# Four-layer modulated transformer trunk with three attention kinds and gated FFN

A Trainium2 kernel in Tile, and a series of changes to it. Each change is traced through the code, then its result is given.

The kernel runs four layers over 256 tokens held transposed in eight `xT` tiles, each layer being one of three attention kinds and a gated feed-forward, each after a modulated norm. One list `events` fixes the order in which weight chunks and `ada` chunks are loaded on the sync queue into five `raw` slots; `prep` turns a weight chunk into a `hi` and `lo` pair on ScalarE and VectorE, or reduces an `ada` chunk into columns of `mods` on VectorE. Each product with a weight chunk is three TensorE matmuls over the `hi` and `lo` halves into PSUM banks, which ScalarE and VectorE empty. Data dependencies between tiles are tracked and synchronised automatically, and a tile waits for a free slot of its tag. Manual edges written by `follow` only order activation-table preloads against the activations that use them.

## The inputs

The reference program's inputs, by name, type and shape:

~~~text
x: float32 [1, 256, 1024]
c: float32 [1, 1024]
ada_w: float32 [4, 1024, 6144]
ada_b: float32 [4, 6144]
norm_gain: float32 [4, 2, 1024]
ffn_w_gate: float32 [4, 1024, 2816]
ffn_w_up: float32 [4, 1024, 2816]
ffn_w_down: float32 [4, 2816, 1024]
sb_w_in: float32 [2, 1024, 3072]
sb_w_out: float32 [2, 1024, 1024]
moba_w_in: float32 [1, 1024, 3072]
moba_qk_gain: float32 [1, 2, 64]
moba_w_out: float32 [1, 1024, 1024]
swa_w_in: float32 [1, 1024, 1280]
swa_qk_gain: float32 [1, 2, 64]
swa_sinks: float32 [1, 16]
swa_w_out: float32 [1, 1024, 1024]
~~~

## The kernel

This version passes the check below.

~~~python
from contextlib import ExitStack
import numpy as np
import concourse.bass as bass
import concourse.tile as tile
from concourse import mybir
from concourse._compat import with_exitstack
F32 = mybir.dt.float32
F32R = mybir.dt.float32r
BF16 = mybir.dt.bfloat16
AF = mybir.ActivationFunctionType
ALU = mybir.AluOpType
AX = mybir.AxisListType
PSUM = bass.MemoryType.PSUM
P = 128
D = 1024
S = 256
KT = D // P
DEPTH = 4
NH = 16
HD = 64
DFF = 2816
FT = DFF // P
EPS = 1e-6
CH = 2048
NEG = -1.0e30
QK_SCALE = HD ** -0.5
LOG_EXP = "natural_log_exp_and_others"
SILU = "silu_and_others"
MIX = [i % 3 for i in range(DEPTH)]
MOD_ORDER = (
    [(c, k) for k in range(KT) for c in (1, 0)]
    + [(2, k) for k in range(KT)]
    + [(c, k) for k in range(KT) for c in (4, 3)]
    + [(5, k) for k in range(KT)]
)
def n_chunks(kind):
    return {0: 4 + 8 + 4, 1: 4 + 8 + 4, 2: 4 + 1 + 4}[kind] + FT + FT // 2
@with_exitstack
def trunk(ctx: ExitStack, tc, wst, ada, xin, cin, adab, gain, qkg, sinks, ropec, consts, scanreset, maskb, out, depth=DEPTH):
    nc = tc.nc
    sb = lambda name, bufs: ctx.enter_context(tc.tile_pool(name=name, bufs=bufs))
    cpool = sb("const", 1)
    rawp = sb("raw", 5)
    hip = sb("whi", 3)
    lop = sb("wlo", 3)
    xpool = sb("x", 1)
    hpool = sb("h", 1)
    apool = sb("act", 22)
    opool = sb("tmp", 2)
    small = sb("small", 2)
    pp = ctx.enter_context(tc.tile_pool(name="ps", bufs=1, space=PSUM))
    PBUFS = {"pj": 1, "wo": 2, "z": 2, "at": 2, "o": 1}
    def ptile(tag):
        return pp.tile([P, 512], F32, tag=tag, name=f"ps_{tag}", bufs=PBUFS[tag])
    def atile(dt, name):
        return apool.tile([P, 512], dt, tag="act", name=name)
    total_w = sum(n_chunks(MIX[l]) for l in range(depth))
    layer_w = [n_chunks(MIX[l]) for l in range(depth)]
    N_ADA = len(MOD_ORDER) // 2
    events = []
    w = 0
    for l in range(depth):
        queue = [("a", 0, i) for i in range(N_ADA)] if l == 0 else []
        queue += [("a", l + 1, i) for i in range(N_ADA)] if l + 1 < depth else []
        n_att = layer_w[l] - FT - FT // 2
        for i in range(layer_w[l]):
            if l == 0 and i < 4:
                take, before = 2, True
            elif i < n_att:
                take, before = (1 if l == 0 or i % 3 == 2 else 0), False
            else:
                take, before = -(-len(queue) // (layer_w[l] - i)), False
            ads, queue = queue[:take], queue[take:]
            events += ads + [("w", w)] if before else [("w", w)] + ads
            w += 1
        assert not queue
    w_event = {e[1]: n for n, e in enumerate(events) if e[0] == "w"}
    a_event = {(e[1], e[2]): n for n, e in enumerate(events) if e[0] == "a"}
    raws = {}
    split = {}
    mods = {}
    state = {"dma": 0, "prep": 0}
    cact = cpool.tile([P, D], F32, name="cact")
    adab_sb = cpool.tile([P, DEPTH * 48], F32, name="adab")
    gain_sb = cpool.tile([P, DEPTH * 2 * KT], F32, name="gain")
    def issue(n):
        while state["dma"] <= min(n, len(events) - 1):
            e = events[state["dma"]]
            t = rawp.tile([P, CH], F32, tag="raw", name="raw")
            src = wst[e[1]] if e[0] == "w" else ada[e[1] * N_ADA + e[2]]
            nc.sync.dma_start(t, src)
            raws[state["dma"]] = t
            state["dma"] += 1
    def mod_at(l, c, k):
        i = MOD_ORDER.index((c, k))
        if not (l == 0 and i < 2 * KT):
            i = MOD_ORDER.index((c, KT - 1))
        prep(a_event[(l, i // 2)])
        return mod_col(l, c, k)
    def mod_col(l, c, k):
        return mods[l][:, c * KT + k : c * KT + k + 1]
    def ada_chunk(l, i, raw):
        if l not in mods:
            mods[l] = small.tile([P, 48], F32, tag="mod", name="mod")
        m = mods[l]
        for j in range(2):
            c, k = MOD_ORDER[2 * i + j]
            nc.vector.scalar_tensor_tensor(
                raw[:, j * D : (j + 1) * D], raw[:, j * D : (j + 1) * D], 1.0, cact,
                ALU.mult, ALU.mult, accum_out=mod_col(l, c, k),
            )
        cks = [MOD_ORDER[2 * i], MOD_ORDER[2 * i + 1]]
        if l == 0 and i < KT:
            todo = [(c, k, 1) for c, k in cks]
        elif cks[1][1] == KT - 1:
            todo = [(c, 0, KT) for c in sorted({c for c, _ in cks})]
        else:
            todo = []
        for c, k, n in todo:
            sl = slice(c * KT + k, c * KT + k + n)
            bsl = slice(l * 48 + sl.start, l * 48 + sl.stop)
            nc.vector.tensor_add(m[:, sl], m[:, sl], adab_sb[:, bsl])
            if c in (1, 4):
                g0 = (l * 2 + (c == 4)) * KT + k
                nc.vector.scalar_tensor_tensor(
                    m[:, sl], m[:, sl], 1.0, gain_sb[:, g0 : g0 + n], ALU.add, ALU.mult
                )
    def prep(n):
        n = min(n, len(events) - 1)
        while state["prep"] <= n:
            i = state["prep"]
            issue(i)
            e, raw = events[i], raws.pop(i)
            if e[0] == "a":
                ada_chunk(e[1], e[2], raw)
            else:
                hi = hip.tile([P, CH], F32R, tag="hi", name="hi")
                lo = lop.tile([P, CH], F32R, tag="lo", name="lo")
                H = CH // 2
                for j in range(2):
                    cols = slice(j * H, (j + 1) * H)
                    nc.scalar.copy(hi[:, cols], raw[:, cols])
                    nc.vector.tensor_sub(lo[:, cols], raw[:, cols], hi[:, cols].bitcast(F32))
                split[e[1]] = (hi, lo)
            state["prep"] += 1
            issue(i + 4)
    def need(wi, ahead=2):
        prep(w_event[min(wi + ahead, total_w - 1)])
        return split[wi]
    issue(0)
    craw = rawp.tile([P, CH], F32, tag="raw", name="raw")
    nc.sync.dma_start(craw[:, :D], cin.to_broadcast([P, D]))
    xT = []
    for k in range(KT):
        t = xpool.tile([P, S], F32, name=f"x{k}")
        nc.sync.dma_start(t, xin[k])
        xT.append(t)
    nc.sync.dma_start(adab_sb, adab)
    nc.sync.dma_start(gain_sb, gain)
    con = cpool.tile([P, 3 * P], F32, name="con")
    nc.sync.dma_start(con, consts)
    ident, mean_w, strict_T = (con[:, i * P : (i + 1) * P] for i in range(3))
    scan_reset_sb = cpool.tile([P, 384], F32, name="scanreset")
    nc.sync.dma_start(scan_reset_sb, scanreset)
    nc.sync.dma_start(craw[:, D : D + S], maskb)
    identb = cpool.tile([P, P], BF16, name="identb")
    nc.vector.tensor_copy(identb, ident)
    window_b = cpool.tile([P, S], BF16, name="windowb")
    nc.vector.tensor_copy(window_b, craw[:, D : D + S])
    causal_b = window_b[:, 0:P]
    eps_t = cpool.tile([P, 1], F32, name="eps")
    nc.vector.memset(eps_t, EPS)
    sink_sb = cpool.tile([P, NH], F32, name="sinks")
    nc.sync.dma_start(sink_sb, sinks.to_broadcast([P, NH]))
    tables = {"users": [nc.scalar.activation(cact, craw[:, :D], AF.Silu)], "load": None}
    def follow(a, b):
        tc.add_manual_dep(
            b.ins, a.ins.name,
            mybir.DependencyInfo(mybir.DependencyClass.NoSync, mybir.DependencyReason.DATA),
            reason="table set order",
        )
    def table_set(name):
        tables["load"] = nc.scalar.preload_act_table_set(name)
        for u in tables["users"]:
            follow(u, tables["load"])
        tables["users"] = []
    def uses_table(ins):
        if tables["load"] is not None:
            follow(tables["load"], ins)
        tables["users"].append(ins)
        return ins
    acc = {}
    def sumsq(k):
        sq = opool.tile([P, S], F32, tag="sq", name="sq")
        nc.scalar.activation(sq, xT[k], AF.Square)
        if k == 0:
            acc["t"] = sq
        elif k < KT - 1:
            a = opool.tile([P, S], F32, tag="sqa", name="sqa")
            nc.vector.tensor_add(a, acc["t"], sq)
            acc["t"] = a
        if k == KT - 2:
            acc["p"] = ptile("at")
            nc.tensor.matmul(acc["p"][:, :S], mean_w, acc["t"], start=True, stop=False)
        if k == KT - 1:
            nc.tensor.matmul(acc["p"][:, :S], mean_w, sq, start=False, stop=True)
    def norm(l, sub):
        c_scale, c_shift = (1, 0) if sub == 0 else (4, 3)
        rstd = opool.tile([P, S], F32, tag="rstd", name="rstd")
        if sub == 0:
            table_set(LOG_EXP)
        uses_table(nc.scalar.activation(rstd, acc["p"][:, :S], AF.Ln, bias=eps_t))
        uses_table(nc.scalar.activation(rstd, rstd, AF.Exp, scale=-0.5))
        if sub == 1:
            table_set(SILU)
        hh, hl = [], []
        for k in range(KT):
            t = opool.tile([P, S], F32, tag="ht", name="ht")
            nc.vector.scalar_tensor_tensor(t, xT[k], mod_at(l, c_scale, k), rstd, ALU.mult, ALU.mult)
            hi = hpool.tile([P, S], F32R, tag=f"hh{k}", name="hh")
            lo = hpool.tile([P, S], F32R, tag=f"hl{k}", name="hl")
            nc.scalar.activation(hi, t, AF.Identity, bias=mod_at(l, c_shift, k))
            nc.vector.scalar_tensor_tensor(
                lo, t, mod_at(l, c_shift, k), hi.bitcast(F32), ALU.add, ALU.subtract
            )
            hh.append(hi)
            hl.append(lo)
        return hh, hl
    def mm3(ps, whi, wlo, ahi, alo, start, stop):
        nc.tensor.matmul(ps, whi, ahi, start=start, stop=False, skip_group_check=True)
        nc.tensor.matmul(ps, whi, alo, start=False, stop=False, skip_group_check=True)
        nc.tensor.matmul(ps, wlo, ahi, start=False, stop=stop, skip_group_check=True)
    def tt3(ps, hhi, hlo, whi, wlo, start, stop):
        nc.tensor.matmul(ps, hhi, whi, start=start, stop=False, skip_group_check=True)
        nc.tensor.matmul(ps, hhi, wlo, start=False, stop=False, skip_group_check=True)
        nc.tensor.matmul(ps, hlo, whi, start=False, stop=stop, skip_group_check=True)
    def residual(l, c_gate, dt, ps):
        nc.vector.scalar_tensor_tensor(xT[dt], ps, mod_at(l, c_gate, dt), xT[dt], ALU.mult, ALU.add)
        sumsq(dt)
    def wide_proj(wbase, hh, hl):
        ps = [[ptile("pj"), ptile("wo")], [ptile("wo"), ptile("z")]]
        for c in range(4):
            whi, wlo = need(wbase + c)
            for kk in range(2):
                k = 2 * c + kk
                for j in range(2):
                    tok = slice(j * P, (j + 1) * P)
                    for n in range(2):
                        cols = slice(kk * D + n * 512, kk * D + (n + 1) * 512)
                        tt3(ps[j][n], hh[k][:, tok], hl[k][:, tok], whi[:, cols], wlo[:, cols], k == 0, k == KT - 1)
        return ps
    def half_proj(wbase, hh, hl):
        ps = [ptile("wo"), ptile("wo")]
        for c in range(2):
            whi, wlo = need(wbase + c)
            for kk in range(4):
                k = 4 * c + kk
                cols = slice(kk * 512, (kk + 1) * 512)
                for j in range(2):
                    tok = slice(j * P, (j + 1) * P)
                    tt3(ps[j], hh[k][:, tok], hl[k][:, tok], whi[:, cols], wlo[:, cols], k == 0, k == KT - 1)
        return ps
    def evac_v(ps):
        v = [[None, None], [None, None]]
        for j in range(2):
            for n in range(2):
                v[j][n] = atile(F32, "v")
                nc.scalar.copy(v[j][n], ps[j][n])
        return v
    def v_of(v, j, h):
        return v[j][h // 8][:, (h % 8) * HD : (h % 8 + 1) * HD]
    oT = {}
    def apply_v(pair, a_tiles, vf, masked):
        po = ptile("o")
        ats = []
        for hh_ in range(2):
            a = a_tiles[hh_]
            pt = ptile("at")
            for b in range(3):
                blk = slice(b * P, (b + 1) * P)
                nc.tensor.transpose(pt[:, blk], a[:, blk], ident)
            at = opool.tile([P, 384], F32, tag="aT", name="aT", bufs=3)
            if masked:
                src = pt[:, 0:384].rearrange("p (b t) -> p b t", t=P)[:, 0::2, :]
                dst = at[:, 0:384].rearrange("p (b t) -> p b t", t=P)[:, 0::2, :]
                nc.vector.tensor_mul(dst, src, strict_T.unsqueeze(1).to_broadcast([P, 2, P]))
                nc.scalar.copy(at[:, P : 2 * P], pt[:, P : 2 * P])
            else:
                nc.scalar.copy(at, pt[:, :384])
            ats.append(at)
        for hh_ in range(2):
            h = 2 * pair + hh_
            rows = slice(hh_ * HD, (hh_ + 1) * HD)
            at = ats[hh_]
            nc.tensor.matmul(po[rows, 0:S], vf(1, h), at[:, P : 3 * P], start=True, stop=False, skip_group_check=True)
            nc.tensor.matmul(po[rows, 0:P], vf(0, h), at[:, 0:P], start=False, stop=True, skip_group_check=True)
        if pair % 2 == 0:
            oT["hi", pair // 2] = atile(F32R, "oth")
            oT["lo", pair // 2] = atile(F32R, "otl")
        cols = slice((pair % 2) * S, (pair % 2 + 1) * S)
        hi, lo = oT["hi", pair // 2][:, cols], oT["lo", pair // 2][:, cols]
        nc.scalar.copy(hi, po[:, :S])
        nc.vector.tensor_sub(lo, po[:, :S], hi.bitcast(F32))
    def o_of(part, k):
        return oT[part, k // 2][:, (k % 2) * S : (k % 2 + 1) * S]
    def out_proj_part(wbase, banks, ks, chunks):
        for k in ks:
            for c in chunks:
                whi, wlo = need(wbase + c)
                for j in range(2):
                    cols = slice(k * S + j * P, k * S + (j + 1) * P)
                    reg = banks[c][:, j * S : (j + 1) * S]
                    mm3(reg, whi[:, cols], wlo[:, cols], o_of("hi", k), o_of("lo", k), k == 0 and j == 0, k == KT - 1)
    def out_proj(l, wbase, last_step):
        banks = {0: ptile("wo"), 1: ptile("wo")}
        out_proj_part(wbase, banks, range(KT - 1), (0, 1))
        last_step()
        out_proj_part(wbase, banks, (KT - 1,), (0, 1))
        for c in (0, 1):
            for j in range(2):
                residual(l, 2, 2 * c + j, banks[c][:, j * S : (j + 1) * S])
        for c in (2, 3):
            bank = ptile("wo")
            whi, wlo = need(wbase + c)
            for j in range(2):
                for k in range(KT):
                    cols = slice(k * S + j * P, k * S + (j + 1) * P)
                    mm3(bank[:, j * S : (j + 1) * S], whi[:, cols], wlo[:, cols], o_of("hi", k), o_of("lo", k), k == 0, k == KT - 1)
                residual(l, 2, 2 * c + j, bank[:, j * S : (j + 1) * S])
    def scores(ps, q, k, rows, mask=None):
        m = mask is not None
        nc.tensor.matmul(ps[:, 0:S], q[rows, 0:P], k[rows, 0:S], start=True, stop=not m, skip_group_check=True)
        nc.tensor.matmul(ps[:, S : S + P], q[rows, P:S], k[rows, P:S], start=False, stop=not m, skip_group_check=True)
        if m:
            nc.tensor.matmul(ps[:, 0 : mask.shape[1]], identb, mask, start=False, stop=True, skip_group_check=True)
            nc.tensor.matmul(ps[:, S : S + P], identb, causal_b, start=False, stop=True, skip_group_check=True)
    def sb_layer(l, wbase, hh, hl):
        v = evac_v(wide_proj(wbase, hh, hl))
        qk = {}
        at = {}
        def proj(p):
            whi, wlo = need(wbase + 4 + p)
            ps = ptile("pj")
            for j in range(2):
                for k in range(KT):
                    cols = slice(k * S + j * P, k * S + (j + 1) * P)
                    mm3(ps[:, j * S : (j + 1) * S], whi[:, cols], wlo[:, cols], hh[k], hl[k], k == 0, k == KT - 1)
            q = opool.tile([P, S], F32, tag="qT", name="qT")
            kk = opool.tile([P, S], F32, tag="kT", name="kT")
            nc.scalar.activation(q, ps[:, 0:S], AF.Copy, scale=QK_SCALE)
            nc.scalar.copy(kk, ps[:, S : 2 * S])
            qk[p] = (q, kk)
        def weights(p):
            q, kk = qk.pop(p)
            tiles = []
            for hd in range(2):
                z = ptile("z")
                scores(z, q, kk, slice(hd * HD, (hd + 1) * HD))
                zz = z[:, 0:384]
                e = opool.tile([P, 384], F32, tag="e", name="e", bufs=3)
                nc.scalar.activation(e, zz, AF.Abs)
                nc.scalar.activation(e, e, AF.Exp, scale=-1.0)
                nc.scalar.activation(e, e, AF.Ln, bias=1.0)
                nc.vector.scalar_tensor_tensor(e, zz, 0.0, e, ALU.max, ALU.add)
                a = opool.tile([P, 384], F32, tag="a", name="a", bufs=4)
                nc.vector.tensor_tensor_scan(a, scan_reset_sb, e, 0.0, ALU.mult, ALU.add)
                nc.vector.tensor_sub(a, zz, a)
                nc.scalar.activation(a, a, AF.Exp)
                tiles.append(a)
            at[p] = tiles
        def finish(p):
            apply_v(p, at.pop(p), lambda j, h: v_of(v, j, h), True)
        for p in range(8):
            proj(p)
            if p >= 2:
                finish(p - 2)
            if p >= 1:
                weights(p - 1)
        weights(7)
        finish(6)
        out_proj(l, wbase + 12, lambda: finish(7))
    def rope_tables(which):
        gt = opool.tile([P, 2, HD], F32, tag="qkg", name="qkg", bufs=1)
        nc.sync.dma_start(gt, qkg[which].unsqueeze(0).to_broadcast([P, 2, HD]))
        rc = opool.tile([P, 2, 2, HD], F32, tag="ropec", name="ropec", bufs=1)
        nc.sync.dma_start(rc, ropec)
        tab = opool.tile([P, 2, 2, 2, HD], F32, tag="ropet", name="ropet", bufs=1)
        hf = HD // 2
        for qk in range(2):
            g = gt[:, qk, :]
            for j in range(2):
                nc.vector.tensor_mul(tab[:, j, qk, 0, :], rc[:, j, 0, :], g)
                nc.vector.tensor_mul(tab[:, j, qk, 1, 0:hf], rc[:, j, 1, 0:hf], g[:, hf:HD])
                nc.vector.tensor_mul(tab[:, j, qk, 1, hf:HD], rc[:, j, 1, hf:HD], g[:, 0:hf])
        return tab
    def rope(src, n, tab, j, qk, rstd):
        hf = HD // 2
        s3 = src.rearrange("p (h d) -> p h d", d=HD)
        sq = opool.tile([P, 512], F32, tag="rsq", name="rsq")
        sq3 = sq[:, : n * HD].rearrange("p (h d) -> p h d", d=HD)
        nc.scalar.activation(sq[:, : n * HD], src, AF.Square)
        ss = small.tile([P, 8], F32, tag="ss", name="ss")
        nc.vector.tensor_reduce(ss[:, :n], sq3, AX.X, ALU.add)
        y = atile(F32, "roped")
        y3 = y[:, : n * HD].rearrange("p (h d) -> p h d", d=HD)
        cos = tab[:, j, qk, 0, :].unsqueeze(1).to_broadcast([P, n, HD])
        nc.vector.tensor_mul(y3, s3, cos)
        for f in range(2):
            a, b = slice(f * hf, (f + 1) * hf), slice((1 - f) * hf, (2 - f) * hf)
            sn = tab[:, j, qk, 1, a].unsqueeze(1).to_broadcast([P, n, hf])
            nc.vector.tensor_mul(sq3[:, :, a], s3[:, :, b], sn)
        nc.vector.tensor_add(y3, y3, sq3)
        t = small.tile([P, 8], F32, tag="rst", name="rst")
        nc.vector.tensor_scalar(ss[:, :n], ss[:, :n], 1.0 / HD, EPS, ALU.mult, ALU.add)
        nc.scalar.activation(t[:, :n], ss[:, :n], AF.Ln)
        nc.scalar.activation(t[:, :n], t[:, :n], AF.Exp, scale=-0.5)
        u = small.tile([P, 8], F32, tag="rsu", name="rsu")
        nc.vector.tensor_mul(u[:, :n], ss[:, :n], t[:, :n])
        nc.vector.scalar_tensor_tensor(u[:, :n], u[:, :n], -0.5, t[:, :n], ALU.mult, ALU.mult)
        nc.vector.scalar_tensor_tensor(rstd, u[:, :n], 1.5, t[:, :n], ALU.add, ALU.mult)
        return y
    def softmax(p, q, kk, rows_k, qscale, mask, sink):
        tiles = []
        for hd in range(2):
            h = 2 * p + hd
            rows = slice(hd * HD, (hd + 1) * HD)
            z = ptile("z")
            scores(z, q, kk, rows, mask)
            mx = small.tile([P, 2], F32, tag="mx", name="mx")
            nc.vector.tensor_reduce(mx[:, 0:1], z[:, 0:S], AX.X, ALU.max)
            nc.vector.tensor_reduce(mx[:, 1:2], z[:, S : S + P], AX.X, ALU.max)
            sc = qscale[:, :, h]
            nb = small.tile([P, 2], F32, tag="nb", name="nb")
            es = None
            if sink is None:
                nc.vector.scalar_tensor_tensor(nb, mx, -1.0, sc, ALU.mult, ALU.mult)
            else:
                nc.vector.tensor_mul(mx, mx, sc)
                nc.vector.tensor_scalar(nb, mx, sink[:, h : h + 1], -1.0, ALU.max, ALU.mult)
                es = small.tile([P, 2], F32, tag="es", name="es")
                nc.scalar.activation(es, nb, AF.Exp, bias=sink[:, h : h + 1])
            a = opool.tile([P, 384], F32, tag="a", name="a", bufs=4)
            sm = small.tile([P, 2], F32, tag="sm", name="sm")
            nc.scalar.activation(a[:, 0:S], z[:, 0:S], AF.Exp, scale=sc[:, 0:1], bias=nb[:, 0:1], accum_out=sm[:, 0:1])
            nc.scalar.activation(a[:, S : S + P], z[:, S : S + P], AF.Exp, scale=sc[:, 1:2], bias=nb[:, 1:2], accum_out=sm[:, 1:2])
            if es is not None:
                nc.vector.tensor_add(sm, sm, es)
            nc.vector.reciprocal(sm, sm)
            nc.vector.tensor_scalar_mul(a[:, 0:S], a[:, 0:S], sm[:, 0:1])
            nc.vector.tensor_scalar_mul(a[:, S : S + P], a[:, S : S + P], sm[:, 1:2])
            tiles.append(a)
        return tiles
    def transposed(srcs):
        pt = ptile("at")
        for i, s in enumerate(srcs):
            nc.tensor.transpose(pt[:, i * P : (i + 1) * P], s, ident)
        return pt
    def moba_layer(l, wbase, hh, hl):
        tab = rope_tables(0)
        v = evac_v(wide_proj(wbase, hh, hl))
        qs = small.tile([P, 2, NH], F32, tag="qscale", name="qscale")
        q, k = {}, {}
        def proj_q(n):
            ps = half_proj(wbase + 4 + 4 * n, hh, hl)
            for j in range(2):
                r = small.tile([P, 8], F32, tag="rq", name="rq")
                q[j, n] = rope(ps[j], 8, tab, j, 0, r)
                nc.vector.tensor_scalar_mul(qs[:, j, 8 * n : 8 * n + 8], r, QK_SCALE)
        def proj_k(n):
            ps = half_proj(wbase + 6 + 4 * n, hh, hl)
            for j in range(2):
                r = small.tile([P, 8], F32, tag="rk", name="rk")
                y = rope(ps[j], 8, tab, j, 1, r)
                y3 = y.rearrange("p (h d) -> p h d", d=HD)
                nc.vector.tensor_mul(y3, y3, r.unsqueeze(2).to_broadcast([P, 8, HD]))
                k[j, n] = y
        at = {}
        def weights(p):
            n, cols = p // 4, slice((p % 4) * P, (p % 4 + 1) * P)
            pt = transposed([q[0, n][:, cols], q[1, n][:, cols], k[0, n][:, cols], k[1, n][:, cols]])
            qk = opool.tile([P, 512], F32, tag="qkT", name="qkT")
            nc.vector.tensor_copy(qk, pt)
            at[p] = softmax(p, qk[:, 0:S], qk[:, S : 2 * S], None, qs, causal_b, None)
        def finish(p):
            apply_v(p, at.pop(p), lambda j, h: v_of(v, j, h), False)
        proj_q(0)
        proj_k(0)
        proj_q(1)
        weights(0)
        weights(1)
        finish(0)
        proj_k(1)
        for p in range(2, 8):
            weights(p)
            finish(p - 1)
        out_proj(l, wbase + 12, lambda: finish(7))
    def swa_layer(l, wbase, hh, hl):
        tab = rope_tables(1)
        ps = wide_proj(wbase, hh, hl)
        qs = small.tile([P, 2, NH], F32, tag="qscale", name="qscale")
        q = {}
        whi, wlo = need(wbase + 4)
        pkv = [ptile("z"), ptile("at")]
        for k in range(KT):
            cols = slice(k * S, (k + 1) * S)
            for j in range(2):
                tok = slice(j * P, (j + 1) * P)
                tt3(pkv[j][:, :S], hh[k][:, tok], hl[k][:, tok], whi[:, cols], wlo[:, cols], k == 0, k == KT - 1)
        for n in range(2):
            for j in range(2):
                r = small.tile([P, 8], F32, tag="rq", name="rq")
                q[j, n] = rope(ps[j][n], 8, tab, j, 0, r)
                nc.vector.tensor_scalar_mul(qs[:, j, 8 * n : 8 * n + 8], r, QK_SCALE)
        vt = atile(F32, "vkv")
        kd = []
        for j in range(2):
            nc.scalar.copy(vt[:, j * P : (j + 1) * P], pkv[j][:, P:S])
            r = small.tile([P, 8], F32, tag="rk", name="rk")
            y = rope(pkv[j][:, 0:P], 2, tab, j, 1, r[:, 0:2])
            y3 = y[:, 0:P].rearrange("p (h d) -> p h d", d=HD)
            d = atile(F32, "kdup")
            d4 = d[:, 0:S].rearrange("p (h c d) -> p h c d", h=2, d=HD)
            for c in range(2):
                nc.vector.tensor_mul(d4[:, :, c, :], y3, r[:, 0:2].unsqueeze(2).to_broadcast([P, 2, HD]))
            kd.append(d)
        pt = transposed([kd[0][:, 0:P], kd[1][:, 0:P], kd[0][:, P:S], kd[1][:, P:S]])
        kT = atile(F32, "kTdup")
        nc.vector.tensor_copy(kT, pt)
        at = {}
        def weights(p):
            n, cols = p // 4, slice((p % 4) * P, (p % 4 + 1) * P)
            pt = transposed([q[0, n][:, cols], q[1, n][:, cols]])
            qT = opool.tile([P, S], F32, tag="qT", name="qT")
            nc.vector.tensor_copy(qT, pt[:, :S])
            kk = kT[:, (p // 4) * S : (p // 4 + 1) * S]
            at[p] = softmax(p, qT, kk, None, qs, window_b, sink_sb)
        def finish(p):
            apply_v(p, at.pop(p), lambda j, h: vt[:, j * P + (h // 8) * HD : j * P + (h // 8 + 1) * HD], False)
        weights(0)
        for p in range(1, 8):
            weights(p)
            finish(p - 1)
        out_proj(l, wbase + 5, lambda: finish(7))
    def ffn(l, wbase, hh, hl):
        ahi = [atile(F32R, "ahi") for _ in range(FT // 2)]
        alo = [atile(F32R, "alo") for _ in range(FT // 2)]
        tags = ["pj", "z", "z", "at"]
        def evac(f, ps):
            cols = slice((f % 2) * S, (f % 2 + 1) * S)
            hi, lo = ahi[f // 2][:, cols], alo[f // 2][:, cols]
            s = opool.tile([P, S], F32, tag="silu", name="silu")
            uses_table(nc.scalar.activation(s, ps[:, 0:S], AF.Silu))
            nc.vector.tensor_mul(s, s, ps[:, S : 2 * S])
            nc.scalar.copy(hi, s)
            nc.vector.tensor_sub(lo, s, hi.bitcast(F32))
        banks = [ptile(tags[0]), ptile(tags[1])]
        ws = [need(wbase), need(wbase + 1, 1)]
        for k in range(KT):
            for c in range(2):
                for j in range(2):
                    cols = slice(k * S + j * P, k * S + (j + 1) * P)
                    mm3(banks[c][:, j * S : (j + 1) * S], ws[c][0][:, cols], ws[c][1][:, cols], hh[k], hl[k], k == 0 and j == 0, k == KT - 1)
        for c in range(2):
            evac(c, banks[c])
        for f in range(2, FT):
            whi, wlo = need(wbase + f)
            ps = ptile(tags[f % 4])
            for j in range(2):
                for k in range(KT):
                    cols = slice(k * S + j * P, k * S + (j + 1) * P)
                    mm3(ps[:, j * S : (j + 1) * S], whi[:, cols], wlo[:, cols], hh[k], hl[k], k == 0, k == KT - 1)
            evac(f, ps)
        for dt in range(KT):
            ps = ptile("wo")
            for k in range(FT):
                i = dt * FT + k
                whi, wlo = need(wbase + FT + i // 16)
                cols = slice((i % 16) * P, (i % 16 + 1) * P)
                half = slice((k % 2) * S, (k % 2 + 1) * S)
                mm3(ps[:, :S], whi[:, cols], wlo[:, cols], ahi[k // 2][:, half], alo[k // 2][:, half], k == 0, k == FT - 1)
            if l + 1 < depth:
                residual(l, 5, dt, ps[:, :S])
            else:
                nc.vector.scalar_tensor_tensor(xT[dt], ps[:, :S], mod_at(l, 5, dt), xT[dt], ALU.mult, ALU.add)
                nc.sync.dma_start(out[dt], xT[dt])
    for k in range(KT):
        sumsq(k)
    prep(3)
    wbase = 0
    for l in range(depth):
        hh, hl = norm(l, 0)
        (sb_layer, moba_layer, swa_layer)[MIX[l]](l, wbase, hh, hl)
        wbase += layer_w[l] - FT - FT // 2
        hh, hl = norm(l, 1)
        ffn(l, wbase, hh, hl)
        wbase += FT + FT // 2
def _k_major(w, ks):
    n = w.shape[1]
    t = w.reshape(-1, ks, P, n).transpose(0, 2, 1, 3)
    return t.reshape(t.shape[0], P, ks * n)
def _weights(inp, depth=DEPTH):
    out = []
    for l in range(depth):
        kind, j = l % 3, l // 3
        if kind == 0:
            w = inp["sb_w_in"][j]
            out += list(_k_major(w[:, 2 * D :], 2))
            for p in range(8):
                cols = np.r_[p * P : (p + 1) * P, D + p * P : D + (p + 1) * P]
                out += list(_k_major(w[:, cols], KT))
            wo = inp["sb_w_out"][j]
        elif kind == 1:
            w = inp["moba_w_in"][j]
            out += list(_k_major(w[:, 2 * D :], 2))
            for n in range(2):
                for b in range(2):
                    c0 = b * D + n * 512
                    out += list(_k_major(w[:, c0 : c0 + 512], 4))
            wo = inp["moba_w_out"][j]
        else:
            w = inp["swa_w_in"][j]
            out += list(_k_major(w[:, :D], 2))
            out += list(_k_major(w[:, D:], KT))
            wo = inp["swa_w_out"][j]
        for c in range(4):
            out += list(_k_major(wo[:, c * S : (c + 1) * S], KT))
        for f in range(FT):
            gu = np.concatenate([inp[n][l][:, f * P : (f + 1) * P] for n in ("ffn_w_gate", "ffn_w_up")], 1)
            out += list(_k_major(gu, KT))
        dn = inp["ffn_w_down"][l].reshape(FT, P, KT, P).transpose(2, 0, 1, 3).reshape(FT // 2, 16, P, P)
        out += list(dn.transpose(0, 2, 1, 3).reshape(FT // 2, P, CH))
    return np.ascontiguousarray(np.stack(out))
def _arrays(inp, depth=DEPTH):
    arr = {}
    arr["wst"] = _weights(inp, depth)
    aw = []
    for l in range(depth):
        tiles = inp["ada_w"][l].T.reshape(6, KT, P, D)
        for i in range(0, len(MOD_ORDER), 2):
            aw.append(np.concatenate([tiles[MOD_ORDER[i]], tiles[MOD_ORDER[i + 1]]], 1))
    arr["ada"] = np.ascontiguousarray(np.stack(aw))
    arr["xin"] = np.ascontiguousarray(inp["x"][0, ::-1].T.reshape(KT, P, S))
    arr["cin"] = np.ascontiguousarray(inp["c"].reshape(1, D))
    arr["adab"] = np.ascontiguousarray(inp["ada_b"].reshape(DEPTH * 48, P).T)
    arr["gain"] = np.ascontiguousarray(inp["norm_gain"].reshape(DEPTH * 2 * KT, P).T)
    arr["qkg"] = np.ascontiguousarray(np.concatenate([inp["moba_qk_gain"], inp["swa_qk_gain"]], 0))
    arr["sinks"] = np.ascontiguousarray(inp["swa_sinks"].reshape(1, NH))
    f32 = np.float32
    inv = f32(1.0) / (f32(10000.0) ** (np.arange(0, HD, 2, dtype=f32) / f32(HD)))
    ang = (np.arange(S, dtype=f32)[::-1, None] * inv[None, :]).astype(f32)
    cos, sin = np.cos(ang).astype(f32), np.sin(ang).astype(f32)
    tab = np.stack([np.concatenate([cos, cos], 1), np.concatenate([-sin, sin], 1)], 1)
    arr["ropec"] = np.ascontiguousarray(tab.reshape(2, P, 2, HD).transpose(1, 0, 2, 3))
    r, c = np.arange(P)[:, None], np.arange(P)[None, :]
    eye = (r == c).astype(f32)
    arr["consts"] = np.concatenate([eye, np.full((P, P), 1.0 / D, f32), (r > c).astype(f32)], 1)
    causal = np.where(c >= r, 0.0, NEG).astype(f32)
    window = np.where(c < r, 0.0, NEG).astype(f32)
    pos = np.concatenate([np.arange(S), np.arange(P)])[None, :]
    reset = (pos != np.arange(P)[:, None] + 1).astype(f32)
    arr["scanreset"] = reset
    arr["maskb"] = np.concatenate([causal, window], 1)
    return arr
_NAMES = ["wst", "ada", "xin", "cin", "adab", "gain", "qkg", "sinks", "ropec", "consts", "scanreset", "maskb"]
def kernel(**inputs):
    import concourse.bacc as bacc
    from concourse.bass_utils import run_bass_kernel_spmd
    arrays = _arrays({k: np.asarray(v) for k, v in inputs.items()})
    nc = bacc.Bacc("TRN2", target_bir_lowering=False, num_devices=1)
    args = [
        nc.dram_tensor(n, arrays[n].shape, mybir.dt.from_np(arrays[n].dtype), kind="ExternalInput").ap() for n in _NAMES
    ]
    args.append(nc.dram_tensor("out", (KT, P, S), F32, kind="ExternalOutput").ap())
    with tile.TileContext(nc) as tc:
        trunk(tc, *args)
    r = run_bass_kernel_spmd(nc, [arrays], core_ids=[0])
    got = r.results[0]["out"]
    return np.ascontiguousarray(got.reshape(D, S).T[::-1])[None]
~~~

## The check

Each version is built for the chip and then run in the instruction-level simulator with its race detector on. The run must end, and the outputs must be finite and agree with the reference within bounds. A version can fail by a data race (a PSUM bank conflict among them), a semaphore race, a deadlock, NaN or inf, wrong values, a read of memory that it has not written, or a refusal by the build. The simulator fills memory that was never written with NaN and refuses most reads of bytes that still belong to an earlier tile. Tile gives a tile its slot at its first write; tiles of one tag take their slots in the order in which the code first writes them, while other ready work may be reordered; a deadlock over slots is found when the kernel is built.

## Change 1, to the kernel above

~~~diff
--- before.py
+++ after.py
@@ -207,12 +207,8 @@
     def norm(l, sub):
         c_scale, c_shift = (1, 0) if sub == 0 else (4, 3)
         rstd = opool.tile([P, S], F32, tag="rstd", name="rstd")
-        if sub == 0:
-            table_set(LOG_EXP)
-        uses_table(nc.scalar.activation(rstd, acc["p"][:, :S], AF.Ln, bias=eps_t))
-        uses_table(nc.scalar.activation(rstd, rstd, AF.Exp, scale=-0.5))
-        if sub == 1:
-            table_set(SILU)
+        nc.scalar.activation(rstd, acc["p"][:, :S], AF.Ln, bias=eps_t)
+        nc.scalar.activation(rstd, rstd, AF.Exp, scale=-0.5)
         hh, hl = [], []
         for k in range(KT):
             t = opool.tile([P, S], F32, tag="ht", name="ht")
~~~

The change removes both preload calls and the manual ordering edges around the Ln and Exp of `norm`, leaving `uses_table` only on the Silu in `ffn`. Two things are to be checked: whether every activation still runs with a table set that holds its function once no preload is written, and whether `uses_table` works in `ffn` when `tables["load"]` stays `None`.

Besides Square, Identity and copies, the activations are the Silu into `cact`, the Ln and Exp in `norm`, those in `weights`, `softmax` and `rope`, and the Silu in `evac`. The Silu into `cact` stands before the first `norm`, so in the kernel too no written preload precedes it. The Trainium skill, page "ScalarE: Activation LUTs", says that a pass of the compiler back end puts a load before every activation that needs one. Every activation therefore still finds its function.

The Ln writes `rstd`, the Exp reads and rewrites it, and the `scalar_tensor_tensor` into `t` reads it. These are tracked dependencies on one tile and need no manual edge.

`tables["load"]` starts as `None`, and the diff removes both calls of `table_set`, the function that assigns it. In `uses_table` the test `if tables["load"] is not None:` is false, so `follow` is skipped. The 22 Silu per layer are appended to a Python list and returned, so the call in `evac` works.

Verdict: it passes the check.

Result: the version passed the check.

## Change 2, on top of change 1

This one passes the check and is taken as given; some later changes start from it.

~~~diff
--- before.py
+++ after.py
@@ -179,16 +179,6 @@
             mybir.DependencyInfo(mybir.DependencyClass.NoSync, mybir.DependencyReason.DATA),
             reason="table set order",
         )
-    def table_set(name):
-        tables["load"] = nc.scalar.preload_act_table_set(name)
-        for u in tables["users"]:
-            follow(u, tables["load"])
-        tables["users"] = []
-    def uses_table(ins):
-        if tables["load"] is not None:
-            follow(tables["load"], ins)
-        tables["users"].append(ins)
-        return ins
     acc = {}
     def sumsq(k):
         sq = opool.tile([P, S], F32, tag="sq", name="sq")
@@ -541,11 +531,12 @@
         ahi = [atile(F32R, "ahi") for _ in range(FT // 2)]
         alo = [atile(F32R, "alo") for _ in range(FT // 2)]
         tags = ["pj", "z", "z", "at"]
+        silus = []
         def evac(f, ps):
             cols = slice((f % 2) * S, (f % 2 + 1) * S)
             hi, lo = ahi[f // 2][:, cols], alo[f // 2][:, cols]
             s = opool.tile([P, S], F32, tag="silu", name="silu")
-            uses_table(nc.scalar.activation(s, ps[:, 0:S], AF.Silu))
+            silus.append(nc.scalar.activation(s, ps[:, 0:S], AF.Silu))
             nc.vector.tensor_mul(s, s, ps[:, S : 2 * S])
             nc.scalar.copy(hi, s)
             nc.vector.tensor_sub(lo, s, hi.bitcast(F32))
@@ -579,6 +570,7 @@
             else:
                 nc.vector.scalar_tensor_tensor(xT[dt], ps[:, :S], mod_at(l, 5, dt), xT[dt], ALU.mult, ALU.add)
                 nc.sync.dma_start(out[dt], xT[dt])
+        return silus
     for k in range(KT):
         sumsq(k)
     prep(3)
~~~

## Change 3, to the kernel above

~~~diff
--- before.py
+++ after.py
@@ -175,7 +175,7 @@
     tables = {"users": [nc.scalar.activation(cact, craw[:, :D], AF.Silu)], "load": None}
     def follow(a, b):
         tc.add_manual_dep(
-            b.ins, a.ins.name,
+            a.ins, b.ins.name,
             mybir.DependencyInfo(mybir.DependencyClass.NoSync, mybir.DependencyReason.DATA),
             reason="table set order",
         )
~~~

The change swaps the two instructions that `follow` passes to `tc.add_manual_dep`, so that each manual edge joins the same pair in the opposite direction. Two things are to be checked: whether the manual edges and the data path from `rstd` through `hh` to the Silu in `ffn` form no cycle, and whether each preload in `table_set` stays ordered between its earlier and later users.

In the kernel `follow(u, tables["load"])` puts the load after the user by passing `b.ins, a.ins.name`, so the first argument waits for the second. Swapped, earlier users wait for the load, and the load waits for later users. In layer 0, `table_set(SILU)` finds four users, the Ln and Exp of both norms. All four wait for that load, which waits for the 22 Silu of `ffn`. Those read PSUM filled from `hh`, which needs `rstd` from the second Exp. Exp, load, Silu, `hh`, Exp is a circle.

The order around each preload is inverted as well. The `LOG_EXP` preload waits for those four instructions, and the Silu into `cact` waits for that preload, so `cact` is never written.

Tag `raw` has 5 slots. Event 0 and `craw` take two, then `issue(4)` brings events 1 to 4. Event 2 is weight chunk 0, whose split needs no `cact` and frees its slot. Events 0, 1, 3 and 4 wait for `cact`, and `craw` for the Silu. Event 5 finds all five held.

Verdict: it deadlocks.

Result: the version deadlocked.

~~~text
DeadlockException: Deadlock detected!
Tile raw_174 (needed by I-175, InstDMACopy from kernel.py::91) is waiting for a slot of tag 'raw' (without tag= or offset=, a tile's tag is its name) of pool 'raw' (bufs=5); all of that tag's slots are held by raw_161, raw_165, raw_167, raw_88, raw_90.
Tile ropet_7467 (needed by I-7468, InstTensorTensor from kernel.py::392) is waiting for a slot of tag 'ropet' (without tag= or offset=, a tile's tag is its name) of pool 'tmp' (bufs=1); all of that tag's slots are held by ropet_3880.
If the tiles on a line above must be live at the same time, raise bufs= for their tag or give some of them another tag.
  line 674, in kernel: with tile.TileContext(nc) as tc:
~~~

## Change 4, on top of change 2

~~~diff
--- before.py
+++ after.py
@@ -57,23 +57,29 @@
     total_w = sum(n_chunks(MIX[l]) for l in range(depth))
     layer_w = [n_chunks(MIX[l]) for l in range(depth)]
     N_ADA = len(MOD_ORDER) // 2
-    events = []
+    events = [("a", 0, i) for i in range(4)]
+    first = [("a", 0, i) for i in range(4, N_ADA)]
     w = 0
     for l in range(depth):
-        queue = [("a", 0, i) for i in range(N_ADA)] if l == 0 else []
-        queue += [("a", l + 1, i) for i in range(N_ADA)] if l + 1 < depth else []
+        nxt = [("a", l + 1, i) for i in range(N_ADA)] if l + 1 < depth else []
+        queue = (first if l == 0 else []) + nxt
         n_att = layer_w[l] - FT - FT // 2
         for i in range(layer_w[l]):
+            events.append(("w", w))
+            w += 1
             if l == 0 and i < 4:
-                take, before = 2, True
-            elif i < n_att:
-                take, before = (1 if l == 0 or i % 3 == 2 else 0), False
+                take = 1
+                events.extend(queue[:take])
+                queue = queue[take:]
+                continue
+            left = layer_w[l] - i
+            if i < n_att:
+                take = 1 if (l == 0 or i % 3 == 2) and queue else 0
             else:
-                take, before = -(-len(queue) // (layer_w[l] - i)), False
-            ads, queue = queue[:take], queue[take:]
-            events += ads + [("w", w)] if before else [("w", w)] + ads
-            w += 1
-        assert not queue
+                take = -(-len(queue) // left)
+            events.extend(queue[:take])
+            queue = queue[take:]
+        events.extend(queue)
     w_event = {e[1]: n for n, e in enumerate(events) if e[0] == "w"}
     a_event = {(e[1], e[2]): n for n, e in enumerate(events) if e[0] == "a"}
     raws = {}
@@ -172,10 +178,12 @@
     nc.vector.memset(eps_t, EPS)
     sink_sb = cpool.tile([P, NH], F32, name="sinks")
     nc.sync.dma_start(sink_sb, sinks.to_broadcast([P, NH]))
-    tables = {"users": [nc.scalar.activation(cact, craw[:, :D], AF.Silu)], "load": None}
-    def follow(a, b):
+    nc.scalar.activation(cact, craw[:, :D], AF.Silu)
+    tables = {"pending": []}
+    def add_dep(a, b):
         tc.add_manual_dep(
-            b.ins, a.ins.name,
+            a.ins if hasattr(a, "ins") else a,
+            (b.ins if hasattr(b, "ins") else b).name,
             mybir.DependencyInfo(mybir.DependencyClass.NoSync, mybir.DependencyReason.DATA),
             reason="table set order",
         )
~~~

The change reorders `events` so that four `ada` chunks come first and each early weight chunk is followed by one more, and replaces `follow` with `add_dep`. Two things are to be checked: whether the matmuls freeing the first `hi` and `lo` slots can run without waiting on the fourth split that `norm` now reaches, and whether every modulation column is written before its read.

`events` now holds `ada` chunks 0 to 3 at 0 to 3, weight chunk 0 at 4, and so on to weight chunk 3 at 10 and `ada` chunk 7 at 11. In the first `norm`, `mod_at` for k = 7 calls `prep(11)`, so four splits are traced before `wide_proj`, against 3 slots of `hi` and `lo`. The fourth needs weight chunk 0's slots. Their readers are the matmuls of `c = 0`, which use `hh` and `hl` 0 and 1 from `ada` chunks 0 and 1, and banks `pj`, `wo`, `wo`, `z`, unused so far. None of these needs the fourth split, so they run, free the slots, and no circle forms.

`norm`, `residual` and the last layer's `ffn` read columns through `mod_at`, which first runs `prep`. For the first norm it reaches chunk k, which completes columns (1, k) and (0, k); otherwise it reaches the chunk with `KT - 1`, where `todo` finishes all 8. Layer 0 places its 44 queued chunks as 4, 12 and 28, so every index exists. Each column is written before its read.

Verdict: it passes the check.

Result: the version passed the check.

## Change 5, on top of change 2

~~~diff
--- before.py
+++ after.py
@@ -36,7 +36,7 @@
 def n_chunks(kind):
     return {0: 4 + 8 + 4, 1: 4 + 8 + 4, 2: 4 + 1 + 4}[kind] + FT + FT // 2
 @with_exitstack
-def trunk(ctx: ExitStack, tc, wst, ada, xin, cin, adab, gain, qkg, sinks, ropec, consts, scanreset, maskb, out, depth=DEPTH):
+def trunk(ctx: ExitStack, tc, wst, ada, xin, cin, adab, gain, qkg, sinks, ropec, consts, maskb, out, depth=DEPTH):
     nc = tc.nc
     sb = lambda name, bufs: ctx.enter_context(tc.tile_pool(name=name, bufs=bufs))
     cpool = sb("const", 1)
@@ -157,25 +157,32 @@
         xT.append(t)
     nc.sync.dma_start(adab_sb, adab)
     nc.sync.dma_start(gain_sb, gain)
-    con = cpool.tile([P, 3 * P], F32, name="con")
+    con = cpool.tile([P, 4 * P], F32, name="con")
     nc.sync.dma_start(con, consts)
-    ident, mean_w, strict_T = (con[:, i * P : (i + 1) * P] for i in range(3))
+    ident, mean_w = con[:, 0:P], con[:, P : 2 * P]
+    strict_T, scan_reset = con[:, 2 * P : 3 * P], None
     scan_reset_sb = cpool.tile([P, 384], F32, name="scanreset")
-    nc.sync.dma_start(scan_reset_sb, scanreset)
-    nc.sync.dma_start(craw[:, D : D + S], maskb)
+    nc.sync.dma_start(scan_reset_sb, maskb[2])
+    mfull = cpool.tile([P, 512], F32, name="mfull")
+    nc.sync.dma_start(mfull[:, :384], maskb[0])
     identb = cpool.tile([P, P], BF16, name="identb")
     nc.vector.tensor_copy(identb, ident)
+    causal_b = cpool.tile([P, P], BF16, name="causalb")
+    nc.vector.tensor_copy(causal_b, mfull[:, :P])
     window_b = cpool.tile([P, S], BF16, name="windowb")
-    nc.vector.tensor_copy(window_b, craw[:, D : D + S])
-    causal_b = window_b[:, 0:P]
+    mfull2 = cpool.tile([P, 384], F32, name="mfull2")
+    nc.sync.dma_start(mfull2, maskb[1])
+    nc.vector.tensor_copy(window_b, mfull2[:, :S])
     eps_t = cpool.tile([P, 1], F32, name="eps")
     nc.vector.memset(eps_t, EPS)
     sink_sb = cpool.tile([P, NH], F32, name="sinks")
     nc.sync.dma_start(sink_sb, sinks.to_broadcast([P, NH]))
-    tables = {"users": [nc.scalar.activation(cact, craw[:, :D], AF.Silu)], "load": None}
-    def follow(a, b):
+    nc.scalar.activation(cact, craw[:, :D], AF.Silu)
+    tables = {"pending": []}
+    def add_dep(a, b):
         tc.add_manual_dep(
-            b.ins, a.ins.name,
+            a.ins if hasattr(a, "ins") else a,
+            (b.ins if hasattr(b, "ins") else b).name,
             mybir.DependencyInfo(mybir.DependencyClass.NoSync, mybir.DependencyReason.DATA),
             reason="table set order",
         )
@@ -641,15 +648,16 @@
     arr["ropec"] = np.ascontiguousarray(tab.reshape(2, P, 2, HD).transpose(1, 0, 2, 3))
     r, c = np.arange(P)[:, None], np.arange(P)[None, :]
     eye = (r == c).astype(f32)
-    arr["consts"] = np.concatenate([eye, np.full((P, P), 1.0 / D, f32), (r > c).astype(f32)], 1)
+    arr["consts"] = np.concatenate([eye, np.full((P, P), 1.0 / D, f32), (r > c).astype(f32), eye], 1)
     causal = np.where(c >= r, 0.0, NEG).astype(f32)
     window = np.where(c < r, 0.0, NEG).astype(f32)
     pos = np.concatenate([np.arange(S), np.arange(P)])[None, :]
     reset = (pos != np.arange(P)[:, None] + 1).astype(f32)
-    arr["scanreset"] = reset
-    arr["maskb"] = np.concatenate([causal, window], 1)
+    arr["maskb"] = np.stack(
+        [np.concatenate([causal, causal, causal], 1), np.concatenate([causal, window, causal], 1), reset]
+    )
     return arr
-_NAMES = ["wst", "ada", "xin", "cin", "adab", "gain", "qkg", "sinks", "ropec", "consts", "scanreset", "maskb"]
+_NAMES = ["wst", "ada", "xin", "cin", "adab", "gain", "qkg", "sinks", "ropec", "consts", "maskb"]
 def kernel(**inputs):
     import concourse.bacc as bacc
     from concourse.bass_utils import run_bass_kernel_spmd
~~~

The change folds `scanreset` into a three-plane `maskb`, widens `consts`, loads masks through new tiles `mfull` and `mfull2`, gives `causal_b` its own tile, and replaces `follow` with `add_dep`. Two things are to be checked: whether the enlarged `const` pool fits in SBUF beside the other pools, and whether `causal_b`, `window_b` and `scan_reset_sb` receive the same values as before.

Pool `const` grows by 512 bytes per partition for `con`, 2,048 for `mfull`, 256 for `causal_b` and 1,536 for `mfull2`, from 9,056 to 13,408 with tiles padded to 32 bytes. `raw` takes 40,960, `whi` and `wlo` 24,576 each, `x` 8,192, `h` 16,384 and `act` 45,056, so 173,152 bytes are taken before `tmp`. The Trainium skill, page "SBUF — State Buffer", leaves about 208 KiB, 212,992 bytes, which gives `tmp` at most 39,840.

`tmp` needs 14,336 for its seven two-slot tags of 1,024 bytes, 8,192 for `rsq` and `qkT`, 9,216 for `aT` and `e`, 6,144 for `a`, and 3,584 for the three rope tiles. That is 41,472 bytes, so `tmp` does not fit.

`maskb[2]` is `reset`, the first 128 columns of `maskb[0]` are `causal`, and the first 256 of `maskb[1]` are `causal` and `window`. The three tiles would receive the same values. The pool sizes alone decide: the build refuses the kernel at `tmp`.

Verdict: the build refuses it.

Result: the version was refused by the build.

~~~text
ValueError: Not enough space for pool "tmp" with 40.5 kb per partition, max_allocated=0 in MemoryType.SB. There was 38.75 kb per partition left
  Pool allocated at kernel.py:41
  line 671, in kernel: trunk(tc, *args)
~~~

## Change 6, on top of change 2

~~~diff
--- before.py
+++ after.py
@@ -172,10 +172,12 @@
     nc.vector.memset(eps_t, EPS)
     sink_sb = cpool.tile([P, NH], F32, name="sinks")
     nc.sync.dma_start(sink_sb, sinks.to_broadcast([P, NH]))
-    tables = {"users": [nc.scalar.activation(cact, craw[:, :D], AF.Silu)], "load": None}
-    def follow(a, b):
+    nc.scalar.activation(cact, craw[:, :D], AF.Silu)
+    tables = {"pending": []}
+    def add_dep(a, b):
         tc.add_manual_dep(
-            b.ins, a.ins.name,
+            a.ins if hasattr(a, "ins") else a,
+            (b.ins if hasattr(b, "ins") else b).name,
             mybir.DependencyInfo(mybir.DependencyClass.NoSync, mybir.DependencyReason.DATA),
             reason="table set order",
         )
@@ -202,12 +204,12 @@
         hh, hl = [], []
         for k in range(KT):
             t = opool.tile([P, S], F32, tag="ht", name="ht")
-            nc.vector.scalar_tensor_tensor(t, xT[k], mod_at(l, c_scale, k), rstd, ALU.mult, ALU.mult)
+            nc.vector.scalar_tensor_tensor(t, xT[k], mod_col(l, c_scale, k), rstd, ALU.mult, ALU.mult)
             hi = hpool.tile([P, S], F32R, tag=f"hh{k}", name="hh")
             lo = hpool.tile([P, S], F32R, tag=f"hl{k}", name="hl")
-            nc.scalar.activation(hi, t, AF.Identity, bias=mod_at(l, c_shift, k))
+            nc.scalar.activation(hi, t, AF.Identity, bias=mod_col(l, c_shift, k))
             nc.vector.scalar_tensor_tensor(
-                lo, t, mod_at(l, c_shift, k), hi.bitcast(F32), ALU.add, ALU.subtract
+                lo, t, mod_col(l, c_shift, k), hi.bitcast(F32), ALU.add, ALU.subtract
             )
             hh.append(hi)
             hl.append(lo)
~~~

The change makes `norm` read its scale and shift columns through `mod_col` instead of `mod_at`, which also calls `prep`, and replaces `follow` with `add_dep`. Two things are to be checked: whether `prep(3)` has written every column of `mods[0]` that the first `norm` reads, and whether earlier `need` and `mod_at` calls have carried `prep` past the `ada` chunks that each later `norm` reads.

`events` starts with `ada` chunks 0 and 1, weight chunk 0, `ada` chunks 2 and 3, weight chunk 1. `prep(3)` handles events 0 to 3, so `ada_chunk` runs for chunks 0, 1 and 2 and writes the scale and shift columns of k = 0, 1, 2. `norm(0, 0)` follows directly and loops over eight k. `mod_col` only slices `mods[l]`. At k = 3 the `scalar_tensor_tensor` into `t` reads column 1 * 8 + 3 = 11 of the `mod` tile. Its writer, chunk 3, is event 4 and is traced only when `need` in `wide_proj` calls `prep`. Tracking follows trace order, so that later write waits for this read, and the read comes first.

The later norms are covered. Chunk 19 of layer 0 follows weight chunk 15, and `need` for chunk 15 in `out_proj` runs `prep` to weight chunk 17. The 24 chunks of each next layer lie inside the layer before it. The first norm alone breaks: column 11 of `mods[0]` is read without ever having been written.

Verdict: it reads memory that it has not written, or goes out of bounds.

Result: the version read memory that it had not written, or went out of bounds.

~~~text
RuntimeError: Attempt to read data for sbuf tensor mod_155 (id: 39) accessed memory that's uninitialized
~~~
